# A change to a kernel

A Trainium2 kernel in raw Bass. Each change is traced through the code before it is run; then its result is given, and at the end why.

## The inputs

From the reference program:

~~~python
D_MODEL = 1024
BATCH = 1
SEQ = 512
DEPTH = 1
MEM_LEN = 256
FOX_HEADS = 8
FOX_HEAD_DIM = 64
DSA_HEADS = 8
DSA_HEAD_DIM = 64
IDX_HEADS = 8
IDX_DIM = 64
MEM_HEADS = 4
MEM_HEAD_DIM = 128
BRANCH_WIDTH = 512
N_BRANCHES = 3
D_FF = 2816
ROPE_THETA = 10000.0
Q_BLOCK = 128
TOPK_MAX = 256
EPS = 1e-6
SPLIT_SIZES = (
    BRANCH_WIDTH, BRANCH_WIDTH, BRANCH_WIDTH,
    FOX_HEADS,
    BRANCH_WIDTH, DSA_HEAD_DIM, DSA_HEAD_DIM,
    IDX_HEADS * IDX_DIM, IDX_DIM, IDX_HEADS,
    BRANCH_WIDTH,
    N_BRANCHES * D_MODEL,
)
SPLIT_POINTS = tuple(int(v) for v in np.cumsum(SPLIT_SIZES)[:-1])
D_IN = int(sum(SPLIT_SIZES))
D_MIX = D_MODEL
C_CONV = D_MIX // 2
C_POOL = D_MIX - C_CONV
CONV_HEADS = 8
CONV_WIDTH = 31
POOL_WINDOWS = (2, 4, 8, 16)
N_POOL_GROUPS = len(POOL_WINDOWS)
POOL_GROUP = C_POOL // N_POOL_GROUPS
D_IN_2 = 2 * C_CONV + C_POOL
D_FF_2 = ((8 * D_MODEL // 3 + 255) // 256) * 256
RMS_EPS = 1e-6
LN_EPS = 1e-5
_drawn_inputs = setup_inputs
def setup_inputs(seed=0):
    out = dict(first_inputs(seed))
    for name, value in second_inputs(seed + 1).items():
        if name != "x":
            out[name + "_2"] = value
    return out
def setup_inputs(seed=0):
    import zlib
    import numpy as np
    out = dict(_drawn_inputs(seed))
    spreads = {}
    factors = {'ffn1_norm': 4.72,
     'mix_norm': 4.511,
     'mem_norm': 8.0,
     'fox_q_norm': 8.0,
     'fox_k_norm': 8.0,
     'dsa_q_norm': 8.0,
     'dsa_k_norm': 8.0,
     'mem_q_norm': 8.0,
     'mem_k_norm': 8.0,
     'ffn2_norm': 6.614,
     'b_in_2': 38.186,
     'b_dw_2': 20.163,
     'ln_g_2': 84.683,
     'ln_b_2': 200.0,
     'g_mix_2': 8.0,
     's_pool_2': 8.0,
     'g_ffn_2': 8.0}
    for name, (base, spread) in spreads.items():
        noise = np.random.default_rng([zlib.crc32(name.encode()), seed]).standard_normal(out[name].shape)
        drawn = base * np.exp(spread * noise) if base else spread * noise
        out[name] = __import__('jax').numpy.asarray(drawn.astype(out[name].dtype))
    for name, factor in factors.items():
        out[name] = (out[name] * factor).astype(out[name].dtype)
    return out
~~~

## The kernel

This version passes the check below. Parts that the changes do not touch are left out, as marked.

~~~python
from contextlib import ExitStack
import numpy as np
import concourse.bass as bass
from concourse import mybir
ALU = mybir.AluOpType
ACT = mybir.ActivationFunctionType
F32 = mybir.dt.float32
F32R = mybir.dt.float32r
I32 = mybir.dt.int32
P = 128
D = 1024
S = 512
MEM = 256
DK = D // P
# ... lines 15 to 30 left out
TURN_RAD = float(2 * np.pi)
# ... lines 32 to 36 left out
IN_STEPS = (["ik"] + ["fq"] * 4 + ["fk"] * 4 + ["iq", "mq", "iq", "dq"] + ["fv", "km", "vm", "dq"] * 3
# ... lines 38 to 42 left out
U_IN = U_DN1 + N_DN
U_BR = U_IN + N_IN
# ... lines 45 to 47 left out
U_IN2 = U_DN2 + N_DN
U_WO2 = U_IN2 + N_IN2
# ... lines 50 to 66 left out
WINDOW_OF = (3, 2, 1, 0)
# ... lines 68 to 71 left out
ITEMS = ([("idx", h, q, (q + 1) * P) for q in range(1, QB) for h in range(HEADS)]
# ... lines 73 to 76 left out
PAIRS, IDX_PAIRS = len(ITEMS) // 2, N_IDX // 2
# ... lines 78 to 80 left out
FILLS = ([14, 14, 20] + [{"idx": 12, "fox": 10, "dsa": 10, "mem": 8}[ITEMS[2 * p][0]] for p in range(PAIRS)]
# ... lines 82 to 85 left out
def gate_steps():
    done, out = 0, []
    for n, k in enumerate(FILLS):
# ... lines 89 to 93 left out
LAST_READ = [next(n for n in range(len(FILLS)) if sum(FILLS[:n + 1]) >= GATE_MM * (GATES - 1) + 3 * k + 3) - FLUSH
             for k in range(DK)]
def build(nc, T):
    ctx = ExitStack()
    with ctx:
# ... lines 99 to 111 left out
        xh = at("input_high", [P, DK, S], F32R)
        xl = at("input_low", [P, DK, S], F32R)
# ... lines 114 to 153 left out
        rstd = at("token_factor", [P, S], F32)
# ... lines 155 to 163 left out
        eps = at("epsilons", [P, 4], F32)
# ... lines 165 to 186 left out
        sq_high = [at(f"square_high{i}", [P, S], F32R, big + (42 + i) * K2) for i in range(2)]
        sq_low = [at(f"square_low{i}", [P, S], F32R, t_at + (3 + i) * K2) for i in range(2)]
        bd_r = at("ones_by_head_rounded", [P, P], F32R, big + 27 * K2 + 1024)
        ones_r = at("ones_rounded", [P, P], F32R, big + 27 * K2 + 1536)
# ... lines 191 to 193 left out
        sel_at = [None, 0, 2 * P, 5 * P]
        bank = [ctx.enter_context(nc.psum_tensor(f"bank{i}", [P, S], F32)) for i in range(8)]
        sems = {}
        def sem(name):
            if name not in sems:
                sems[name] = ctx.enter_context(nc.semaphore(name))
            return sems[name]
        raw_loaded = [sem(f"raw_loaded{i}") for i in range(RING)]
        high_done, low_done, unit_done = sem("high_done"), sem("low_done"), sem("unit_done")
        t_in, sq_in, halves = [tiles[i] for i in (0, 1, 2, 5)], tiles[3:5], tiles[6:8]
# ... lines 204 to 210 stand in the diff
        NORM = ("fq", "fk", "dk", "dq", "mq", "km")
        ROPE = ("iq", "ik", "dq", "dk")
        TURN = ("fv", "vm", "ik", "dk")
        INPUTS = ("ffn1", "mix", "ffn2", "mix2", "ffn3", "final")
        NORMS = ("ffn1", "mix", "mem", "ffn2", "mix2", "ln", "ffn3", "final")
        def fed(name, m):
            return INPUTS.index(name) * DK + m + 1
        def added(name, m):
            return fed(name, m) - DK
        def squares(name):
# ... lines 221 to 223 left out
        def upto_step(steps, kinds, j):
            return sum(k in kinds for k in steps[:j + 1])
        def chunk_of(steps, j):
            return steps[:j].count(steps[j])
        def tokens(kind):
            return MEM if kind in ("km", "vm") else S
        def heads(kind):
            return 1 if kind in ("mq", "km") else 2
# ... lines 232 to 235 left out
        norm_banks = bank[2:4]
# ... lines 237 to 239 left out
            return (fq, dq, mq)[c // 4][:, c % 4, :]
        def chunk_parts(c):
            return (och[:, c - 8, :], ocl[:, c - 8, :]) if c >= 8 else (xh[:, c, :], xl[:, c, :])
        SPLITS = {}
        for c in range(8):
            SPLITS.setdefault(LAST_READ[c] + 1, []).append(c)
        for c in range(8, 12):
            end = max(p for p in range(IDX_PAIRS, PAIRS) if chunk_id(2 * p) == c) + WEIGH_LAG
            SPLITS.setdefault(max(end, LAST_READ[DK - 1] + 2), []).append(c)
        LAST = max(SPLITS) + 1
# ... lines 250 to 255 stand in the diff
            return [g for g in range(GATES) if GATE_STEP[g] + 1 == n]
        def stacked_part(c, b, s):
            return stacked[s * BLOCK:(s + 1) * BLOCK, STACK * (c - 1) + b, TAPS - s:TAPS - s + S]
        def glu_part(c, b):
            return glu[b * BLOCK:(b + 1) * BLOCK, c, TAPS - 1:]
        block = ctx.enter_context(nc.Block())
        @block.sync
        def _(sp):
            sp.dma_start(raw[:, 0, :], T["weights"][0]).then_inc(raw_loaded[0], 16)
            sp.dma_start(vec[:, :], T["vectors"]).then_inc(sem("vectors_loaded"), 16)
# ... lines 266 to 275 left out
            def weights(first, end):
                with sp.Fori(first, end) as i:
                    for s in range(RING):
                        sp.wait_ge(unit_done, i * RING + (s - RING + 1))
                        sp.dma_start(raw[:, s, :], T["weights"][bass.ds(i * RING + s, 1)].rearrange("a p n -> p (a n)")
                                     ).then_inc(raw_loaded[s], 16)
            weights(1, U_IN2 // RING)
            for u in range(U_IN2 // RING * RING, U_WO2 // RING * RING + 2 * RING):
                sp.wait_ge(unit_done, u - RING + 1)
                sp.dma_start(raw[:, u % RING, :], T["weights"][u]).then_inc(raw_loaded[u % RING], 16)
                for c in STACKED:
                    if u == U_IN2 + 2 * c + 6:
# ... lines 288 to 297 left out
        def _(pool):
# ... lines 299 to 323 left out
            low_parts(2, U_IN + 2)
            add_squares("mix")
            for j in range(2, len(IN_STEPS) + 2):
                low_part(U_IN + j)
                m = j - MEM_STEP - 4
# ... lines 329 to 332 left out
                if IN_STEPS[i] in NORM:
                    k, n = upto_step(IN_STEPS, NORM, i), tokens(IN_STEPS[i])
                    pool.wait_ge(sem("in_square_high"), k)
                    pool.tensor_tensor(sq_low[k % 2][:, 0:n], sq_in[k % 2][:, 0:n], sq_high[k % 2][:, 0:n].bitcast(F32),
                                       ALU.subtract).then_inc(sem("in_square_low"), 1)
            for g in range(GATES):
                low_part(gate_unit(g) + 2)
                pool.wait_ge(sem("gates_out"), g + 1)
                pool.tensor_tensor(gate_slot(g), gate_slot(g), rstd[:, :], ALU.mult).then_inc(sem("gates_scaled"), 1)
            low_parts(U_BR + 2, U_GU2 + 2)
            add_squares("ffn2")
            low_parts(U_GU2 + 2, U_IN2 + 2)
            add_squares("mix2")
            low_parts(U_IN2 + 2, U_GU3 + 2)
            add_squares("ffn3")
            low_parts(U_GU3 + 2, UNITS)
            add_squares("final")
        @block.tensor
        def _(pe):
            def products(out, u, k, rh, rl, start, stop):
                w = slice(k * P, (k + 1) * P)
# ... lines 354 to 364 stand in the diff
                    if first and m == held[0]:
                        pe.wait_ge(sem(held[1]), held[2])
                    mm = products(bank[m][:, :], u, m, rh, rl, bool(first), False)
                mm.then_inc(unit_done, 1)
            def spread_last(name, u, first, second):
                pe.wait_ge(low_done, u + 2)
                for m in range(DK):
                    mm = products(bank[m][:, :], u, m, *first, False, False)
                    if m == DK - 1:
                        mm.then_inc(unit_done, 1)
                    mm = products(bank[m][:, :], u + 1, m, *second, False, True)
                    mm.then_inc(sem(f"{name}_gathered") if m < DK - 1 else unit_done, 1)
            def pair_start(name, u0, out0, out1):
                for k in range(DK + 3):
                    for unit, out, c in ((u0, out0, k), (u0 + 1, out1, k - 3)):
                        if not 0 <= c < DK:
                            continue
                        if c == 0:
                            pe.wait_ge(low_done, unit + 1)
                        if unit == u0:
                            pe.wait_ge(sem("input_low"), fed(name, c))
                            if c == 0 and name != "ffn1":
                                pe.wait_ge(sem("residual_added"), added(name, 1))
                        mm = products(out, unit, c, xh[:, c, :], xl[:, c, :], c == 0, c == DK - 1)
                        if c == DK - 1:
                            mm.then_inc(unit_done, 1)
                sums(name)
# ... lines 392 to 405 left out
            def gate_up(name, feed, u0):
                pair_start(feed, u0, bank[0][:, :], bank[1][:, :])
                spread_factor(feed)
                project(u0 + 2, bank[2][:, :], xh, xl, u0 + 3)
                project(u0 + 3, bank[3][:, :], xh, xl, u0 + 4)
                with pe.Fori(1, FC // 2) as i:
                    for c in range(2):
                        pe.wait_ge(sem(f"{name}_banks"), i * 2 + (c - 1))
                        for g in range(2):
                            project(u0 + 2 * c + g, bank[2 * c + g][:, :], xh, xl, i * 4 + (u0 + 2 * c + g + 1))
            def down(name, feed, u0):
                pe.wait_ge(sem(f"{feed}_factor"), 1)
                pe.wait_ge(sem(f"{name}_split"), 3)
                for f in range(2):
                    spread_unit(u0 + f, hh[:, f, :], hl[:, f, :], u0 + f + 1, first=(4, 5, 6, 7, 0, 1, 2, 3) if f == 0 else (), held=(0, f"{name}_banks", FC))
                pe.wait_ge(sem(f"{name}_split"), FC)
                with pe.Fori(0, (FC - 6) // 4) as i:
                    for c in range(4):
                        f = bass.ds(i * 4 + (c + 2), 1)
                        spread_unit(u0 + 2 + c, hh[:, f, :].rearrange("p a n -> p (a n)"),
                                    hl[:, f, :].rearrange("p a n -> p (a n)"), i * 4 + (u0 + c + 3))
                pe.wait_ge(sem(f"{name}_split"), FC + 1)
# ... lines 428 to 433 stand in the diff
                    if j == 2:
                        pair_start("mix", U_IN, proj[0][:, :], proj[1][:, :])
                    if j < n_steps:
                        n = tokens(IN_STEPS[j])
                        if j >= 3:
                            pe.wait_ge(sem("in_taken"), j - 2)
                        if IN_STEPS[j] == "km" and chunk_of(IN_STEPS, j) == 0:
                            pe.wait_ge(sem("mem_low"), DK)
# ... lines 442 to 465 stand in the diff
                            if k > 2:
                                pe.wait_ge(sem("in_turned_out"), k - 2)
                            lo = HD if kind in ("ik", "dk") else 0
                            for b in range(n // P):
                                mm = pe.transpose(bank[4 + k % 2][:, b * P:b * P + P - lo],
                                                  t_in[i % 4][lo:P, b * P:(b + 1) * P], ident[lo:P, lo:P])
                            mm.then_inc(sem("in_turned"), 1)
                    if j == 4:
                        pe.wait_ge(sem("forget_logs"), 1)
                        pe.wait_ge(sem("triangle_loaded"), 16)
                        for b in range(QB):
# ... lines 477 to 485 stand in the diff
                                           start=True, stop=True)
                        mm.then_inc(sem("norm_sum"), 1)
                    if j == MEM_STEP + 12:
                        pe.wait_ge(sem("norm_inverse"), nth("mem"))
                        for b in range(MEM // P):
                            mm = pe.matmul(bank[6][:, b * P:(b + 1) * P], root[:, 1, b:b + 1].to_broadcast([P, P]),
                                           ident[:, :], start=True, stop=True)
                        mm.then_inc(sem("norm_spread"), 1)
            gate_up("g1", "ffn1", U_GU1)
            down("g1", "ffn1", U_DN1)
# ... lines 496 to 503 stand in the diff
                                pe.wait_ge(low_done, u + 1)
                                if g >= 2:
                                    pe.wait_ge(sem("gates_out"), g - 1)
                            w = slice(k * P, (k + 1) * P)
                            mm = pe.matmul(bank[g % 2][:, :], (wl if part == 1 else wh)[:, u % RING, w],
                                           (xl if part == 2 else xh)[:, k, :],
                                           start=(k == 0 and part == 0), stop=(k == DK - 1 and part == 2))
                            if k == DK - 1 and part == 2:
                                mm.then_inc(unit_done, 1)
                            elif g == GATES - 1 and part == 2:
# ... lines 514 to 516 left out
            def fill(n):
                for _ in range(n):
                    next(filler, None)
            stepped(fill)
# ... lines 521 to 585 left out
            pe.wait_ge(sem("in_taken"), len(IN_STEPS))
            pe.wait_ge(sem("in_normed"), upto_step(IN_STEPS, NORM, 99))
            pe.wait_ge(sem("in_roped"), upto_step(IN_STEPS, ROPE, 99))
            pe.wait_ge(sem("in_turned_out"), upto_step(IN_STEPS, TURN, 99))
            pe.wait_ge(sem("shared_keys"), 32)
            pe.wait_ge(sem("mask_rounded"), 1)
            def branch(m, n):
# ... lines 593 to 596 left out
                for k in range(BK):
# ... lines 598 to 602 left out
                    rh, rl, o = ((xh, xl, 0), (xh, xl, 4), (och, ocl, 0))[n]
                    mm = products(bank[3 * (m % 2) + n][:, :], U_BR + b // DK, b % DK,
                                  rh[:, o + k, :], rl[:, o + k, :], k == 0, k == BK - 1)
                    if b % DK == DK - 1:
                        mm.then_inc(unit_done, 1)
                    elif n == 2 and k == BK - 1:
                        mm.then_inc(sem("branches_even"), 1)
            for p in range(PAIRS + WEIGH_LAG):
# ... lines 611 to 619 left out
                fill(FILLS[FLUSH + p])
# ... lines 621 to 664 left out
            def ln_sums():
# ... lines 666 to 668 left out
                pe.wait_ge(sem("in2_taken"), len(IN2_STEPS) - 2)
# ... lines 670 to 672 left out
            def pool_half(first, end):
                for b in range(first, end):
                    u, (k, m) = U_WO2 + b // DK, POOL_HALF[b]
                    if b % DK == 0:
                        pe.wait_ge(low_done, u + 1)
                    if m in (2, 4, 0):
                        pe.wait_ge(sem("mixed_low"), DK - k)
                    if m == 4 and k == 7:
                        pe.wait_ge(sem("pool_out"), 4)
                    if m == 0 and k == 7:
                        pe.wait_ge(sem("ln_scaled"), 4)
                    mm = products(bank[m][:, :], u, b % DK, wo2_high[:, k, :], wo2_low_pool[:, k - 4, :], k == 7, False)
                    if b % DK == DK - 1:
                        mm.then_inc(unit_done, 1)
            pair_start("mix2", U_IN2, proj[0][:, :], proj[1][:, :])
            for j in range(2, len(IN2_STEPS)):
                if j >= 3:
                    pe.wait_ge(sem("in2_taken"), j - 2)
                if j == 2:
                    spread_factor("mix2")
                project(U_IN2 + j, proj[j % 3][:, :], xh, xl, U_IN2 + j + 1)
                if j in CONV_AFTER:
                    conv_taps(CONV_AFTER[j])
                if j == 10:
                    pool_map(0)
            pool_map(1)
            ln_sums()
            pe.wait_ge(sem("in2_taken"), len(IN2_STEPS))
            pool_half(0, 4)
            pool_map(2)
            pool_map(3)
            pool_half(4, DK)
            pe.wait_ge(sem("ln_squares_added"), 3)
            for b in range(QB):
# ... lines 707 to 728 left out
        def _(act):
            def high(u, i=None):
                wait, trip = (lambda c: c) if i is None else (lambda c: i * 4 + c), u // RING + 1
                act.wait_ge(raw_loaded[u % RING], 16 * trip if i is None else i * 16 + 16 * trip)
                if u >= RING or i is not None:
                    act.wait_ge(unit_done, wait(u - RING + 1))
# ... lines 735 to 738 left out
            def feed_chunk(name, gain, m):
                if gain:
                    act.activation(xh[:, m, :], h[:, m, :], ACT.Copy, scale=v(gain, m)).then_inc(sem("input_high"), 1)
                act.activation(tiles[m][:, :], h[:, m, :], ACT.Square).then_inc(sem("input_square"), 1)
            def feed_root(name, src, n=QB, count=D, bias=0):
                act.wait_ge(sem("norm_sum"), nth(name))
                act.activation(root[:, 0, 0:n], src[:, 0:n], ACT.Sqrt, bias=eps[:, bias:bias + 1], scale=1.0 / count
# ... lines 746 to 751 left out
            def take_gates(n, cast=True):
                for g in gates_at(n):
                    if cast:
                        after(gate_unit(g))
                    act.wait_ge(unit_done, gate_unit(g) + 1)
                    act.copy(gate_slot(g), bank[g % 2][:, :]).then_inc(sem("gates_out"), 1)
            def stepped():
                n_steps = len(IN_STEPS)
                for j in range(n_steps + FLUSH):
                    take_gates(j - n_steps - FLUSH)
                    if j < n_steps:
                        after(U_IN + j)
                        if j == 0:
                            feed_root("mix", bank[4])
                        kind, n = IN_STEPS[j], tokens(IN_STEPS[j])
                        if kind in NORM:
                            k = upto_step(IN_STEPS, NORM, j)
                            act.wait_ge(sem("in_taken"), j + 1)
                            if k > 2:
                                act.wait_ge(sem("in_summed"), k - 2)
# ... lines 772 to 784 stand in the diff
                        act.wait_ge(sem("act_own"), 2)
                        act.activation(forget[:, 1], forget[:, 1], ACT.Exp, scale=-1.0).then_inc(sem("act_own"), 1)
                        act.wait_ge(sem("act_own"), 3)
                        act.activation(forget[:, 1], forget[:, 1], ACT.Ln, bias=eps[:, 3:4]
                                       ).then_inc(sem("forget_ln"), 1)
                    m = j - MEM_STEP
                    if 0 <= m < DK:
                        act.wait_ge(sem("mem_loaded"), 16)
                        act.activation(mem_h[:, m, :], mem_in[:, m, :], ACT.Copy, scale=v("mem_norm", m)
                                       ).then_inc(sem("mem_high"), 1)
                    if 0 <= m - 1 < DK:
                        act.wait_ge(sem("mem_low"), m)
                        act.activation(mem_in[:, m - 1, :], mem_in[:, m - 1, :], ACT.Square
# ... lines 798 to 803 stand in the diff
                        act.wait_ge(sem("in_taken"), i + 1)
                        if kind in NORM:
                            act.wait_ge(sem("in_normed"), upto_step(IN_STEPS, NORM, i))
                        if k > 2:
                            act.wait_ge(sem("in_roped"), k - 2)
                        half = HD // 2
                        for to in range(0, HD if kind in ("dk", "ik") else P, half):
                            of = to + (half if to % HD == 0 else -half)
                            mm = act.copy(halves[k % 2][to:to + half, :], t_in[i % 4][of:of + half, :])
                        mm.then_inc(sem("in_rotated"), 1)
# ... lines 814 to 816 left out
                    for t, step in ((ki, 0), (kd, IN_STEPS.index("dk"))):
                        if j == step + 4:
                            act.wait_ge(sem("in_roped"), upto_step(IN_STEPS, ROPE, step))
# ... lines 820 to 839 left out
            def rotary_tables():
# ... lines 841 to 844 left out
                act.activation(cos[:, :], turns[:, :], ACT.Sin, bias=eps[:, 2:3], scale=-1.0
# ... lines 846 to 871 left out
            feed("mix", "mix_norm", U_IN - 1)
            stepped()
            def bias(hd):
                act.dma_start(fbias[hd % 4][:, :], T["forget_sums"][hd, :].partition_broadcast(P)
                              ).then_inc(sem(f"bias_loaded{hd % 4}"), 16)
            act.wait_ge(sem("in_normed"), upto_step(IN_STEPS, NORM, 99))
            act.wait_ge(sem("in_roped"), upto_step(IN_STEPS, ROPE, 99))
            act.wait_ge(sem("in_turned"), upto_step(IN_STEPS, TURN, 99))
            act.wait_ge(sem("forget_stored"), 16)
            for hd in range(4):
                bias(hd)
# ... lines 883 to 889 left out
            for p in range(LAST):
# ... lines 891 to 893 left out
                for n in (2 * p, 2 * p + 1):
# ... lines 895 to 901 left out
                    elif n < len(ITEMS):
# ... lines 903 to 905 left out
                        if kind == "fox" and q == 0 and hd in (2, 4):
                            bias(hd + 2)
                            bias(hd + 3)
                        act.activation(soft[n % 4][:, 0:ext], soft[n % 4][:, 0:ext], ACT.Exp, scale=-1.0,
                                       bias=stat[:, 0, c:c + 1], accum_out=stat[:, 1, c:c + 1]).then_inc(sem("exped"), 1)
# ... lines 911 to 916 left out
                for n in (2 * p, 2 * p + 1):
                    if N_IDX <= n < len(ITEMS):
                        ext, c = ITEMS[n][3], n % 4
                        act.wait_ge(sem("sum_inverse"), n - N_IDX + 1)
                        act.activation(soft[c][:, 0:ext], soft[c][:, 0:ext], ACT.Copy, scale=stat[:, 2, c:c + 1]
                                       ).then_inc(sem("probs"), 1)
                for c in SPLITS.get(p, ()):
# ... lines 924 to 926 left out
                    elif c == DK - 1:
                        act.wait_ge(unit_done, U_BR)
# ... lines 929 to 957 left out
            feed("mix2", "g_mix_2", U_IN2 - 1)
# ... lines 959 to 963 left out
            def take_conv(c):
                act.wait_ge(sem("taps_gathered"), c)
                act.activation(conv[:, c, :], conv_bank[:, :], ACT.Identity, bias=v("b_dw_2", c)
                               ).then_inc(sem("conv_done"), 1)
            def map_out(i):
                g = WINDOW_OF[i]
                act.wait_ge(sem("pool_mapped"), i + 1)
                act.activation(ymix_pool[:, g, :], maps[i % 2][:, :], ACT.Copy, scale=v("s_pool_2", g)
# ... lines 972 to 979 left out
            for j, kind in enumerate(IN2_STEPS):
                c = chunk_of(IN2_STEPS, j)
                if not (j and IN2_STEPS[j - 1] == "s" and chunk_of(IN2_STEPS, j - 1) in STACKED):
                    after(U_IN2 + j)
                if j == 0:
                    feed_root("mix2", bank[4])
                if kind == "s":
                    act.wait_ge(sem("in2_taken"), j + 1)
                    act.activation(sig[:, c % 2, :], sig[:, c % 2, :], ACT.Sigmoid, bias=v("b_in_2", 4 + c)
                                   ).then_inc(sem("glu_sigmoid"), 1)
                    if c in STACKED:
                        after(U_IN2 + j + 1)
                        stack(c)
                if kind == "p":
                    act.wait_ge(sem("in2_taken"), j + 1)
                    act.activation(pool_in[:, c, PADW:], pool_in[:, c, PADW:], ACT.Identity,
                                   bias=v("b_in_2", 8 + WINDOW_OF[c])).then_inc(sem("pool_biased"), 1)
# ... lines 997 to 1008 left out
            feed_root("ln", bank[1], count=4 * P, bias=1)
            after(U_WO2 + 1)
            for c in range(4):
                act.wait_ge(sem("ln_scaled"), c + 1)
                act.activation(ymix[:, c, :], ymix[:, c, :], ACT.Silu, bias=v("ln_b_2", c)).then_inc(sem("ln_out"), 1)
# ... lines 1014 to 1025 left out
        def _(dve):
# ... lines 1027 to 1031 left out
            def low(name, gain, m):
                dve.wait_ge(sem("input_high"), fed(name, m))
                dve.scalar_tensor_tensor(out=xl[:, m, :], in0=h[:, m, :], scalar=v(gain, m),
                                         in1=xh[:, m, :].bitcast(F32), op0=ALU.mult, op1=ALU.subtract
                                         ).then_inc(sem("input_low"), 1)
            def inverse(name, n=QB):
                dve.wait_ge(sem("norm_root"), nth(name))
                dve.reciprocal(root[:, 1, 0:n], root[:, 0, 0:n]).then_inc(sem("norm_inverse"), 1)
# ... lines 1040 to 1049 left out
            def factor(name):
# ... lines 1051 to 1053 left out
                dve.tensor_copy(rstd[:, :], bank[5][:, :]).then_inc(sem(f"{name}_factor"), 1)
                dve.wait_ge(sem(f"{name}_factor"), 1)
            def feed(name, gain, gathered, u_last, share, parts=True):
                for m in range(DK):
                    if m < DK - 1:
                        dve.wait_ge(sem(f"{gathered}_gathered"), m + 1)
                    else:
                        dve.wait_ge(unit_done, u_last + 1)
                    dve.scalar_tensor_tensor(out=h[:, m, :], in0=bank[m][:, :], scalar=share,
                                             in1=h[:, m, :], op0=ALU.mult, op1=ALU.add
# ... lines 1064 to 1068 left out
            def gate_up(name, u0):
                dve.sem_inc(sem(f"{name}_split"), 1)
                with dve.Fori(0, FC // 2) as i:
                    for c in range(2):
                        one = i * 2 + (c + 1)
                        dve.wait_ge(unit_done, i * 4 + (u0 + 2 * c + 1))
                        dve.tensor_tensor(tiles[c][:, :], bank[2 * c][:, :], rstd[:, :], ALU.mult
                                          ).then_inc(sem(f"{name}_gate"), 1)
                        dve.wait_ge(unit_done, i * 4 + (u0 + 2 * c + 2))
                        dve.wait_ge(sem(f"{name}_split"), one)
                        dve.tensor_tensor(tiles[2 + c][:, :], bank[2 * c + 1][:, :], rstd[:, :], ALU.mult
# ... lines 1080 to 1082 left out
                        dve.tensor_tensor(tiles[2 + c][:, :], tiles[2 + c][:, :], tiles[c][:, :], ALU.mult
# ... lines 1084 to 1089 left out
            def stepped():
                n_steps = len(IN_STEPS)
                for j in range(n_steps + FLUSH):
                    if j - MEM_STEP == 12:
                        inverse("mem", MEM // P)
                    if j < n_steps:
                        n = tokens(IN_STEPS[j])
                        i = j - 4
                        if i >= 0:
                            for kinds, name in ((TURN, "turned"), (NORM, "normed"), (ROPE, "roped")):
                                if IN_STEPS[i] in kinds:
                                    dve.wait_ge(sem(f"in_{name}"), upto_step(IN_STEPS, kinds, i))
                        dve.wait_ge(unit_done, U_IN + j + 1)
                        dve.tensor_tensor(t_in[j % 4][:, 0:n], proj[j % 3][:, 0:n],
                                          (mem_rstd if n == MEM else rstd)[:, 0:n], ALU.mult
                                          ).then_inc(sem("in_taken"), 1)
                    i = j - 1
                    if 0 <= i < n_steps and IN_STEPS[i] in TURN:
                        kind, n, c = IN_STEPS[i], tokens(IN_STEPS[i]), chunk_of(IN_STEPS, i)
                        k = upto_step(IN_STEPS, TURN, i)
# ... lines 1110 to 1116 left out
                        else:
# ... lines 1118 to 1120 left out
                            ins.then_inc(sem("forget_in"), 1)
                            dve.tensor_scalar(iw[:, :, :], src[:, :, HEADS:2 * HEADS],
                                              HEADS ** -0.5 * HD ** -0.5, None, ALU.mult
                                              ).then_inc(sem("in_turned_out"), 1)
                    i = j - 2
                    if 0 <= i < n_steps and IN_STEPS[i] in NORM:
                        kind, n, c = IN_STEPS[i], tokens(IN_STEPS[i]), chunk_of(IN_STEPS, i)
                        m = HD if kind == "dk" else P
                        t = t_in[i % 4][0:m, 0:n]
                        out = {"fq": fq, "fk": fk, "mq": mq, "km": km}[kind][:, c, :] if kind[0] != "d" else t
# ... lines 1131 to 1136 stand in the diff
                                                 ).then_inc(sem("in_normed"), 1)
                    i = j - 3
                    if i >= 0 and IN_STEPS[i] in ROPE:
                        k, kind, c = upto_step(IN_STEPS, ROPE, i), IN_STEPS[i], chunk_of(IN_STEPS, i)
                        m = HD if kind in ("dk", "ik") else P
                        t = t_in[i % 4][0:m, :]
                        out = {"iq": iq[:, c, :], "dq": dq[:, c, :], "ik": ki[0:HD, :], "dk": kd[0:HD, :]}[kind]
                        dve.wait_ge(sem("in_rotated"), k)
                        dve.tensor_tensor(halves[k % 2][0:m, :], halves[k % 2][0:m, :], sin[0:m, :], ALU.mult)
# ... lines 1146 to 1157 stand in the diff
                                                 in0=forget[:, 0].rearrange("p b h -> p (b h)"), scalar=0.0,
                                                 in1=forget[:, 1].rearrange("p b h -> p (b h)"),
                                                 op0=ALU.min, op1=ALU.subtract).then_inc(sem("forget_logs"), 1)
                    if j == 5:
                        dve.wait_ge(sem("forget_summed"), 1)
                        dve.tensor_scalar(cum[0:HEADS, :], bank[6][0:HEADS, :], -1.0, None, ALU.mult).then_inc(sem("forget_out"), 1)
                    m = j - MEM_STEP
                    if 0 <= m < DK:
                        dve.wait_ge(sem("mem_high"), m + 1)
                        dve.scalar_tensor_tensor(out=mem_l[:, m, :], in0=mem_in[:, m, :], scalar=v("mem_norm", m),
                                                 in1=mem_h[:, m, :].bitcast(F32), op0=ALU.mult, op1=ALU.subtract
# ... lines 1169 to 1173 left out
            for c, val in enumerate((EPS, LN_EPS, float(np.pi / 2), 1.0)):
                dve.memset(eps[:, c:c + 1], val).then_inc(sem("eps_set"), 1)
            dve.wait_ge(sem("vectors_loaded"), 16)
            for name, scale in (("fox_q_norm", HD ** -0.5), ("dsa_q_norm", HD ** -0.5), ("mem_q_norm", P ** -0.5)):
                own(dve.tensor_scalar(v(name), v(name), scale, None, ALU.mult))
# ... lines 1179 to 1186 left out
            own(dve.tensor_scalar(ang[:, :], turns[:, :], v("inv_freq"), None, ALU.mult))
            own(dve.tensor_scalar(turns_raw[:, :], ang[:, :], 1.0 / TURN_RAD, ROUNDER, ALU.mult, ALU.add))
            own(dve.tensor_scalar(turns[:, :], turns_raw[:, :], -ROUNDER, None, ALU.add))
            for part in TURN_PARTS:
                own(dve.scalar_tensor_tensor(out=ang[:, :], in0=turns[:, :], scalar=-part, in1=ang[:, :],
                                             op0=ALU.mult, op1=ALU.add))
# ... lines 1193 to 1195 left out
            for to in range(0, P, HD):
                half = slice(to, to + HD // 2)
                dve.tensor_scalar(sin[half, :], sin[half, :], -1.0, None, ALU.mult).then_inc(sem("sine_signed"), 1)
            feed("mix", "mix_norm", "g1", U_IN - 1, 0.5)
            factor("mix")
            dve.wait_ge(sem("sine_signed"), P // HD)
            dve.tensor_copy(bd_r[:, :], bd[:, :]).then_inc(sem("ones_rounded"), 1)
            dve.tensor_copy(ones_r[:, :], ones[:, :]).then_inc(sem("ones_rounded"), 1)
# ... lines 1204 to 1206 left out
            def search(r):
# ... lines 1208 to 1210 left out
                if r == ROUNDS - 1:
                    own(dve.tensor_scalar(kept(q), kept(q), TAKEN / 2, MASKED, ALU.is_gt, ALU.mult))
# ... lines 1213 to 1227 left out
            def normalise(n):
# ... lines 1229 to 1232 left out
                dve.reciprocal(stat[:, 2, c:c + 1], stat[:, 1, c:c + 1]).then_inc(sem("sum_inverse"), 1)
            dve.wait_ge(sem("in_roped"), upto_step(IN_STEPS, ROPE, 99))
            dve.wait_ge(sem("in_normed"), upto_step(IN_STEPS, NORM, 99))
            dve.wait_ge(sem("in_turned_out"), upto_step(IN_STEPS, TURN, 99))
            dve.tensor_copy(mask_r[:, :], cmask[:, S - P:S]).then_inc(sem("mask_rounded"), 1)
            pending = []
            for p in range(LAST + 1):
                for n in (2 * p, 2 * p + 1):
                    if n < N_IDX:
                        kind, hd, q, ext = ITEMS[n]
                        dve.wait_ge(sem("relu_done"), n + 1)
                        dve.scalar_tensor_tensor(out=kept(q), in0=soft[n % 4][:, 0:ext], scalar=iw[:, q, hd:hd + 1],
                                                 in1=kept(q) if hd else cmask[:, S - ext:S],
                                                 op0=ALU.mult, op1=ALU.add).then_inc(sem("idx_added"), 1)
# ... lines 1247 to 1265 left out
            for m in range(DK):
                dve.wait_ge(sem("gate_ready"), 3 * (m + 1))
                if m % 2:
                    dve.wait_ge(unit_done, U_BR + (12 * m + 11) // DK + 1)
                else:
                    dve.wait_ge(sem("branches_even"), m // 2 + 1)
                for n in range(3):
                    ins = dve.tensor_tensor(tiles[n][:, :], bank[3 * (m % 2) + n][:, :], gate_slot(n * DK + m),
                                            ALU.mult)
# ... lines 1275 to 1285 left out
            dve.wait_ge(unit_done, U_DN2 + 18)
# ... lines 1287 to 1289 left out
            for b in range(CONV_BLOCKS):
                o = VEC_COLS["w_taps_2"][0] + b * TAP_GROUPS
                dve.tensor_tensor(diagonals[:, b, :, :],
                                  ident_stack[:, :].unsqueeze(1).to_broadcast([P, TAP_GROUPS, BLOCK]),
                                  vec[:, o:o + TAP_GROUPS].unsqueeze(2).to_broadcast([P, TAP_GROUPS, BLOCK]), ALU.mult)
# ... lines 1295 to 1301 left out
            feed("mix2", "g_mix_2", "g2", U_IN2 - 1, 0.5)
            factor("mix2")
            def windows(i):
# ... lines 1305 to 1315 left out
                own(dve.tensor_tensor(src[:, PADW:2 * PADW], src[:, PADW:2 * PADW], vec[:, o:o + PADW], ALU.mult))
                dve.tensor_tensor(pooled[g][:, 0:PADW], src[:, PADW:2 * PADW], pool_in[:, g, PADW:2 * PADW],
                                  ALU.subtract)
                dve.scalar_tensor_tensor(out=pooled[g][:, PADW:], in0=src[:, 2 * PADW:], scalar=1.0 / width,
                                         in1=pool_in[:, g, 2 * PADW:], op0=ALU.mult, op1=ALU.subtract
                                         ).then_inc(sem("pooled"), 1)
            def taps():
                for c, count in DVE_TAPS.items():
                    for k in range(count):
                        w, src, total = v("w_dw_2", c * TAPS + k), glu[:, c, k:k + S], tap_sums[c][:, :]
                        if k == 0:
                            ins = dve.tensor_scalar(total, src, w, v("b_dw_2", c), ALU.mult, ALU.add)
                        else:
                            ins = dve.scalar_tensor_tensor(out=conv[:, c, :] if k == count - 1 else total, in0=src,
                                                           scalar=w, in1=total, op0=ALU.mult, op1=ALU.add)
# ... lines 1331 to 1336 left out
                dve.wait_ge(sem("taps_summed"), 2)
                dve.wait_ge(sem("taps_gathered"), 1)
                dve.tensor_tensor(conv[:, 1, :], conv[:, 1, :], conv_bank[:, :], ALU.add).then_inc(sem("taps_merged"), 1)
            def pool_low(i):
                g = WINDOW_OF[i]
                dve.wait_ge(sem("mixed_high"), i + 1)
                dve.tensor_tensor(wo2_low_pool[:, g, :], ymix_pool[:, g, :], wo2_high[:, 4 + g, :].bitcast(F32), ALU.subtract
                                  ).then_inc(sem("mixed_low"), 1)
            conv_taps, done = taps(), 0
            for j, kind in enumerate(IN2_STEPS):
                c = chunk_of(IN2_STEPS, j)
                out = {"a": tiles[c % 2][:, :], "s": sig[:, c % 2, :], "p": pool_in[:, c, PADW:]}[kind]
                dve.wait_ge(unit_done, U_IN2 + j + 1)
                dve.tensor_tensor(out, proj[j % 3][:, :], rstd[:, :], ALU.mult).then_inc(sem("in2_taken"), 1)
                if kind == "s":
                    if c:
                        next(conv_taps)
                        next(conv_taps)
                        done += 2
                    dve.wait_ge(sem("glu_sigmoid"), c + 1)
                    dve.scalar_tensor_tensor(out=glu[:, c, TAPS - 1:], in0=tiles[c % 2][:, :],
                                             scalar=v("b_in_2", c), in1=sig[:, c % 2, :],
                                             op0=ALU.add, op1=ALU.mult).then_inc(sem("glu_done"), 1)
                    dve.wait_ge(sem("glu_done"), c + 1)
                if kind == "p":
                    if c == 3:
                        pool_low(0)
# ... lines 1364 to 1378 left out
            for c in range(4):
                dve.scalar_tensor_tensor(out=conv[:, c, :], in0=bank[0][:, :], scalar=-1.0 / (4 * P),
                                         in1=conv[:, c, :], op0=ALU.mult, op1=ALU.add
# ... lines 1382 to 1388 left out
            for c in range(4):
                dve.wait_ge(sem("centred"), c + 1)
                dve.scalar_tensor_tensor(out=ymix[:, c, :], in0=conv[:, c, :], scalar=v("ln_g_2", c),
                                         in1=bank[0][:, :], op0=ALU.mult, op1=ALU.mult
# ... lines 1393 to 1404 left out
            for m in range(DK):
                dve.scalar_tensor_tensor(out=out_t[:, m, :], in0=h[:, m, :], scalar=v("g_final_2", m),
                                         in1=bank[5][:, :], op0=ALU.mult, op1=ALU.mult
# ... lines 1408 to 1502 left out
~~~

## The check

Each version is built for the chip and then run in the instruction-level simulator with its race detector on. The run must end, and the outputs must be finite and agree with the reference within bounds. A version can fail by a data race, a semaphore race, a deadlock, NaN or inf, wrong values, a read of memory that it has not written, or a refusal by the build. The simulator fills memory that was never written with NaN and refuses most reads of bytes that still belong to an earlier tile.

## Change 1, to the kernel above

~~~diff
--- before.py
+++ after.py
@@ -204,7 +204,7 @@
         soft, probs_t, cum = [*tiles[2:5], tiles[8]], tiles[5:7], tiles[8]
         fbias = [tiles[0], tiles[1], cos, sin]
         score_banks = bank[2:5]
-        proj = [bank[0], bank[1], bank[7]]
+        proj = [bank[1], bank[0], bank[7]]
         pooled = tiles[4:8]
         ln_sq = [tiles[0][:, :], tiles[1][:, :], tiles[2][:, :], tiles[3][:, :]]
         tap_sums, conv_bank, maps = {0: bank[2], 1: bank[4]}, bank[6], [bank[5], bank[4]]
@@ -250,6 +250,7 @@
         POOL_SQUARES = 5
         MEM_STEP = 0
         SEARCH0 = HEADS // 2
+        HEAD_SUMS_BEHIND = 2
         def gate_unit(g):
             return U_IN + len(IN_STEPS) + g
         def gates_at(n):
@@ -354,11 +355,14 @@
                 pe.matmul(out, wh[:, u % RING, w], rh, start=start, stop=False)
                 pe.matmul(out, wl[:, u % RING, w], rh, start=False, stop=False)
                 return pe.matmul(out, wh[:, u % RING, w], rl, start=False, stop=stop)
-            def project(u, out, rh, rl, low_at, n=S):
+            def project(u, out, rh, rl, low_at, n=S, inside=None, behind=None):
                 pe.wait_ge(low_done, low_at)
                 for k in range(DK):
                     mm = products(out, u, k, rh[:, k, 0:n], rl[:, k, 0:n], k == 0, k == DK - 1)
-                mm.then_inc(unit_done, 1)
+                    if k == DK - 1:
+                        mm.then_inc(unit_done, 1)
+                    if k == behind:
+                        inside()
             def spread_unit(u, rh, rl, low_at, first=(), held=(None,)):
                 pe.wait_ge(low_done, low_at)
                 for m in first or range(DK):
@@ -428,6 +432,19 @@
                 for f in range(FC - 4, FC - 2):
                     spread_unit(u0 + f, hh[:, f, :], hl[:, f, :], u0 + f + 1)
                 spread_last(name, u0 + FC - 2, (hh[:, FC - 2, :], hl[:, FC - 2, :]), (hh[:, FC - 1, :], hl[:, FC - 1, :]))
+            def head_sums(i):
+                kind, n = IN_STEPS[i], tokens(IN_STEPS[i])
+                if kind in NORM:
+                    k = upto_step(IN_STEPS, NORM, i)
+                    if k == 1:
+                        pe.wait_ge(sem("ones_rounded"), 2)
+                    pe.wait_ge(sem("in_square_low"), k)
+                    if k > 2:
+                        pe.wait_ge(sem("in_normed"), k - 2)
+                    group = (bd_r if heads(kind) == 2 else ones_r)[:, :]
+                    pe.matmul(norm_banks[k % 2][:, 0:n], group, sq_high[k % 2][:, 0:n], start=True, stop=False)
+                    pe.matmul(norm_banks[k % 2][:, 0:n], group, sq_low[k % 2][:, 0:n], start=False, stop=True
+                              ).then_inc(sem("in_summed"), 1)
             def stepped(fill):
                 n_steps = len(IN_STEPS)
                 for j in range(2, n_steps + FLUSH):
@@ -442,24 +459,17 @@
                         if j == 2:
                             spread_factor("mix")
                         rh, rl = (mem_h, mem_l) if n == MEM else (xh, xl)
-                        project(U_IN + j, proj[j % 3][:, 0:n], rh, rl, U_IN + j + 1, n)
+                        project(U_IN + j, proj[j % 3][:, 0:n], rh, rl, U_IN + j + 1, n,
+                                inside=lambda: head_sums(j - 2), behind=HEAD_SUMS_BEHIND)
                     else:
-                        fill(FILLS[j - n_steps])
+                        fill(3 * (HEAD_SUMS_BEHIND + 1))
+                        if j - 2 < n_steps:
+                            head_sums(j - 2)
+                        fill(FILLS[j - n_steps] - 3 * (HEAD_SUMS_BEHIND + 1))
                     for i in ((0, 1) if j == 2 else (j - 1,)):
                         if i >= n_steps:
                             continue
                         kind, n = IN_STEPS[i], tokens(IN_STEPS[i])
-                        if kind in NORM:
-                            k = upto_step(IN_STEPS, NORM, i)
-                            if k == 1:
-                                pe.wait_ge(sem("ones_rounded"), 2)
-                            pe.wait_ge(sem("in_square_low"), k)
-                            if k > 2:
-                                pe.wait_ge(sem("in_normed"), k - 2)
-                            group = (bd_r if heads(kind) == 2 else ones_r)[:, :]
-                            pe.matmul(norm_banks[k % 2][:, 0:n], group, sq_high[k % 2][:, 0:n], start=True, stop=False)
-                            pe.matmul(norm_banks[k % 2][:, 0:n], group, sq_low[k % 2][:, 0:n], start=False, stop=True
-                                      ).then_inc(sem("in_summed"), 1)
                         if kind in TURN:
                             k = upto_step(IN_STEPS, TURN, i)
                             pe.wait_ge(sem("in_taken"), i + 1)
@@ -477,9 +487,8 @@
                             mm = pe.matmul(bank[6][0:HEADS, b * P:S], forget[:, 0, b, :], tri[:, 0:S - b * P],
                                            start=(b == 0), stop=(b == QB - 1))
                         mm.then_inc(sem("forget_summed"), 1)
-                    if j == 6:
+                    if j == MEM_STEP + 11:
                         pe.wait_ge(sem("forget_out"), 1)
-                    if j == MEM_STEP + 11:
                         pe.wait_ge(sem("squares_added"), squares("mix") + DK - 1)
                         for b in range(MEM // P):
                             mm = pe.matmul(bank[6][:, b:b + 1], mem_in[:, 0, b * P:(b + 1) * P], ones[:, 0:1],
@@ -496,8 +505,8 @@
             def gate_products():
                 for g in range(GATES):
                     u = gate_unit(g)
-                    if g == 0:
-                        pe.wait_ge(sem("in_taken"), len(IN_STEPS))
+                    if g < 2:
+                        pe.wait_ge(sem("in_taken"), len(IN_STEPS) - 2 * (g == 0))
                     for k in range(DK):
                         for part in range(3):
                             if k == 0 and part == 0:
@@ -772,13 +781,6 @@
                             act.activation(sq_in[k % 2][:, 0:n], t_in[j % 4][:, 0:n], ACT.Square)
                             act.activation(sq_high[k % 2][:, 0:n], t_in[j % 4][:, 0:n], ACT.Square
                                            ).then_inc(sem("in_square_high"), 1)
-                    i = j - 1
-                    if 0 <= i < n_steps and IN_STEPS[i] in NORM:
-                        kind, n = IN_STEPS[i], tokens(IN_STEPS[i])
-                        k = upto_step(IN_STEPS, NORM, i)
-                        act.wait_ge(sem("in_summed"), k)
-                        act.activation(norm_banks[k % 2][:, 0:n], norm_banks[k % 2][:, 0:n], ACT.Sqrt, bias=eps[:, 0:1],
-                                       scale=float(heads(kind)) / P).then_inc(sem("in_rooted"), 1)
                     if j == 2:
                         act.wait_ge(sem("forget_in"), 1)
                         act.activation(forget[:, 1], forget[:, 0], ACT.Abs).then_inc(sem("act_own"), 1)
@@ -798,6 +800,13 @@
                                        ).then_inc(sem("mem_square"), 1)
                     if m == 11:
                         feed_root("mem", bank[6], MEM // P)
+                    i = j - 1
+                    if 0 <= i < n_steps and IN_STEPS[i] in NORM:
+                        kind, n = IN_STEPS[i], tokens(IN_STEPS[i])
+                        k = upto_step(IN_STEPS, NORM, i)
+                        act.wait_ge(sem("in_summed"), k)
+                        act.activation(norm_banks[k % 2][:, 0:n], norm_banks[k % 2][:, 0:n], ACT.Sqrt, bias=eps[:, 0:1],
+                                       scale=float(heads(kind)) / P).then_inc(sem("in_rooted"), 1)
                     i = j - 2
                     if 0 <= i < n_steps and IN_STEPS[i] in ROPE:
                         kind, k = IN_STEPS[i], upto_step(IN_STEPS, ROPE, i)
@@ -1131,6 +1140,9 @@
                         gain = ({"f": "fox_", "d": "dsa_", "m": "mem_", "k": "mem_"}[kind[0]]
                                 + ("k" if kind == "km" else kind[1]) + "_norm")
                         k = upto_step(IN_STEPS, NORM, i)
+                        dve.wait_ge(sem("in_rooted"), k)
+                        root_k = norm_banks[k % 2][:, 0:n]
+                        dve.reciprocal(root_k, root_k).then_inc(sem("in_inverse"), 1)
                         dve.wait_ge(sem("in_inverse"), k)
                         dve.scalar_tensor_tensor(out=out, in0=t, scalar=v(gain)[0:m],
                                                  in1=norm_banks[k % 2][0:m, 0:n], op0=ALU.mult, op1=ALU.mult
@@ -1146,12 +1158,6 @@
                         own(dve.tensor_tensor(t, t, cos[0:m, :], ALU.mult))
                         dve.tensor_tensor(out, t, halves[k % 2][0:m, :], ALU.add).then_inc(sem("in_roped"), 1)
                     m = j - MEM_STEP
-                    i = j - 1
-                    if 0 <= i < n_steps and IN_STEPS[i] in NORM:
-                        k, n = upto_step(IN_STEPS, NORM, i), tokens(IN_STEPS[i])
-                        dve.wait_ge(sem("in_rooted"), k)
-                        root_k = norm_banks[k % 2][:, 0:n]
-                        dve.reciprocal(root_k, root_k).then_inc(sem("in_inverse"), 1)
                     if j == 2:
                         dve.wait_ge(sem("forget_ln"), 1)
                         dve.scalar_tensor_tensor(out=forget[:, 0].rearrange("p b h -> p (b h)"),
~~~

### Trace

1. The diff, hunk by hunk.
- `proj` becomes banks 1, 0, 7. It is shared by the "mix" and "mix2" projections.
- `HEAD_SUMS_BEHIND = 2` is new.
- `project` gains `inside`, called after chunk 2.
- `head_sums(i)` takes over the norm sums: banks 2 and 3, `in_square_low`, `in_normed`, `in_summed`.
- The PE `stepped` calls it for step j-2 inside project j. The tail splits `fill` around it.
- The `forget_out` wait moves from j=6 to j=11.
- Gate 0 waits for `in_taken` len-2 and gate 1 for len.
- ACT's `Sqrt` of step j-1 moves behind the forget and memory work.
- DVE's reciprocal moves from step j-1 to the norm at j-2.

2. Step count. By width: fq, fk, fv, dq, iq, mq, km, vm at 4 each, plus ik and dk, gives 34. The rope code reads `IN_STEPS[i]` at i=j-3 with no upper test, so FLUSH=3 fits.

3. Are the gate banks free? Step 31 has 31%3=1, bank 0. Step 32 is bank 7. Step 33 has 33%3=0, bank 1. Gate 0 writes bank 0 after `in_taken` 32, which covers step 31. Gate 1 writes bank 1 after 34, covering step 33. Meanwhile DVE may read bank 1 while gate 0 writes bank 0, and those are separate banks.

4. Does `pair_start` in swapped banks overwrite a residual? It waits `residual_added >= added(name, 1)`, which is 2 for "mix", before either unit's first product. Both banks 0 and 1 have been read, so the swap is harmless there, and likewise for mix2.

5. First trips of `stepped`. Project 2 calls `head_sums(0)`; ik is not in NORM, so nothing is emitted. Project 3 calls `head_sums(1)`, fq, k=1, bank 3. It waits `ones_rounded` 2, which DVE raises before its stepped part, and `in_square_low` 1, coming from Pool after ACT trip 1's squares, which wait for `in_taken` 2. ACT trip 2 finishes the forget logs and then waits `in_summed` 1 from project 3. DVE trip 2 needs `forget_ln`, which ACT issues before that root. DVE trip 3 takes step 3, then waits `in_rooted` 1. No circle.

6. A middle trip, j. PE project j sums step j-2 and needs its squares (ACT trip j-2) and `in_normed` k-2, a step no later than j-4, from DVE trip j-2 at the latest. ACT trip j waits for the sums of step j-1, inside project j+1. Does that project need something later from ACT? Its weights are unit j+1. `feed("mix", "mix_norm", U_IN - 1)` on ACT and Pool's loop starting at `U_IN + 2` indicate a cast two units ahead, so that cast is ACT trip j-1. Its `in_taken` bound is j-1. ACT's square reuse waits `in_summed` k-2, at most step j-2, done before `in_taken` j+1. This closes.

7. Norm banks. `Sqrt` follows `in_summed` k, the reciprocal follows `in_rooted` k, and the scale multiply waits `in_inverse` k. The next PE write of that bank waits `in_normed` for that k. Writers and readers of one bank are serial. The interleaved `start=True` falls in bank 2 or 3 while the projection accumulates in 0, 1 or 7; the Trainium skill's PSUM page limits the bit clearing to the written bank, so the open sum survives. `t_in[j % 4]` is rewritten only after norm and rope of step j-4.

8. Memory statistics. At j=11 PE waits `forget_out`, then writes bank 6; the previous bank 6 reader is DVE at trip 5. No printed write to bank 6 falls between j=4 and j=11. ACT trip 11 runs `feed_root("mem")` first, met by PE after project 11, then waits for sums of step 10 in project 12. DVE trip 12 starts with the mem inverse, which needs only that root. PE waits `norm_inverse` after project 12. Had the root stayed ahead it would still resolve; as moved it closes too. Step 14 is the first km, later than the spread.

9. Tail. j=34: 9 gate products, sums of step 32, 5 more. j=35: 9 more (23 in all), the call `head_sums(33)`, then 5. Gate 0 has 8*3=24 products, so gate 1's wait for 34 is emitted after `head_sums(33)`. It needs DVE trip 33's take, whose waits are for step 29. The first fill needs `in_taken` 32 and unit 34's low part; ACT trip 32 casts it before its root of step 31, met in project 33. At j=36 there are no sums and fill gets 9+11=20. Totals are unchanged, so `GATE_STEP` still holds.

10. Second user of `proj`: "mix2". The steps are four a, four s, four p: 12. Step 9 is proj[0], now bank 1. Step 10 is proj[1], now bank 0. `ln_sums` holds the line `pe.wait_ge(sem("in2_taken"), len(IN2_STEPS) - 2)`, i.e. 10, covering steps 0 to 9. DVE's centring reads `bank[0]` scaled by -1/(4P), so the layer sum goes to bank 0. Formerly step 9 was its last tenant and 10 sufficed; now step 10 is, and needs 11. By this line alone DVE could still be reading bank 0.

11. Does another dependency order it? The sum reads all four `conv` chunks, so it needs chunk 0 and the merge of chunk 1, both made on DVE in its own stream. The printed s steps advance `conv_taps` by 2 only for c=1,2,3, six calls, and keep `done` for later use. The rest therefore lies in the p steps or after them. If it ends after the take of step 10, the conv wait already implies `in2_taken` 11. The lines that place the last tap, and the other waits of `ln_sums`, are left out. `pool_map(1)` also stands first and needs a DVE product from a p step. The `pe.wait_ge(sem("in2_taken"), len(IN2_STEPS))` that follows protects only `pool_half`.

12. Weighing. The stepped part shows no cycle, no shared bank and no unwritten read; sums and norms keep their values, and all new operands are the old ones. The riskiest access is the layer sum into bank 0 at count 10. Its printed bound is one short, yet its operands come from DVE taps that are mostly outstanding after the last s step and are plausibly finished only after step 10 is taken. The line `done += 2` with six calls is the best printed evidence. The forecast is a narrow pass; if it fails, it would be a data race on bank 0 in the second mixer.

Verdict before the run: it passes the check (chance of passing: 54 in 100).

### Result

The version failed with a data race.

~~~text
PsumBankConflict: PSUM bank conflict (core 0): PE WRITE(bank0) and the earlier DVE READ(bank0) both use PSUM bank 0, partitions 0-31, and nothing orders them: the earlier instruction is DVE instruction #922 and engine PE is only synchronized with DVE instructions through #921.
Prior Instruction I-9869 : DVE TensorTensor wait:S[unit_done]>=221 out=[dt.float32@pool_in_84_set+1072:[[2112, 128], [1, 512]]] in=[dt.float32@bank0_set:[[512, 128], [1, 512]], dt.float32@token_factor_92_set:[[512, 128], [1, 512]]] op=AluOpType.mult  update:S[in2_taken]++1
Current Instruction I-5445 :  PE Matmult wait:S[in2_taken]>=10 out=[dt.float32@bank0_set:[[512, 128], [1, 512]]] in=[dt.float32@conv_out_80_set:[[2048, 128], [1, 512]], dt.float32@ones_89_set:[[128, 128], [1, 128]]] start_tensor_calc=True stop_tensor_calc=False tile_size=(128, 128) tile_position=(0, 0) 
~~~

## Trying a fix

Step 10 found this: DVE instruction #922, waiting `unit_done` 221, takes "mix2" step 10 from bank 0, while PE's layer sum waits only `in2_taken` 10. PE is ordered through #921. The swapped `proj` moved this tenant; the wait in `ln_sums` must count 11.

~~~diff
--- before.py
+++ after.py
@@ -676,5 +676,5 @@
                 pe.wait_ge(sem("taps_merged"), 1)
                 pe.wait_ge(sem("conv_done"), 2)
-                pe.wait_ge(sem("in2_taken"), len(IN2_STEPS) - 2)
+                pe.wait_ge(sem("in2_taken"), len(IN2_STEPS) - 1)
                 for c in range(4):
                     mm = pe.matmul(bank[0][:, :], ones[:, :], conv[:, c, :], start=(c == 0), stop=(c == 3))
~~~

Count 11 includes the take of step 10, the last projection reader of bank 0. That take needs `unit_done` 221 from project 10, which PE issues before `ln_sums`, and PE is already ordered behind #921, so the longer wait closes no circle. Bank 1 now has its last tenant one step earlier, which only relaxes its bound. The remaining risk is a later fault that this stop hid; a pass is likely. Chance of passing: 91 in 100.

The patched version passed the check.

The pass confirms that the count of 11 closes the bank 0 conflict, with no cycle and no second fault in the simulator; the patched version was not run on a chip. The patch cures the fault. It keeps the swapped `proj` and gives up only the overlap of the layer sum with the take of step 10. Restoring the old `proj` would also give bank 0 back to step 9 in "mix2", but it would take back the swap, and gate 0 would again have to wait for all of `len(IN_STEPS)`, since step 33 would be in bank 0. No run tested another hunk alone.

## Why change 1 failed

The message gives the rule: a PE write and a DVE read of one PSUM bank and quadrant (here bank 0, partitions 0-31) must be ordered. Before the change bank 0's last tenant was step 9, which a count of 10 covered.

A chip could give a wrong result if the two overlap: the Trainium skill's PSUM page says a TensorE write and a VectorE read in one bank and quadrant raise a collision error, with mostly wrong data for the reader.

The trace in hindsight. Step 10 found the exact pair and the short count. Step 11 then talked it away: it supposed that the convolution taps end after step 10's take, from "six calls" and `done += 2`, and step 12 called that "plausibly finished". No printed line places the last tap behind step 10, so the suspicion was never closed. The run answers it: the waits for `taps_merged` and `conv_done` stand before the reported matmul, and PE is still ordered only through #921, so neither of them covers the take of step 10. Letting an unproved ordering outweigh a printed count turned a found race into a forecast of a pass.

Step 4's "likewise for mix2" holds for what it asks, the start of that phase. The fault lies at the end of the phase, which step 10 takes up.

Step 3 counts correctly for the first mixer, where the gate waits were adapted to 32 and 34. That adaptation, `len(IN_STEPS) - 2 * (g == 0)`, points to the need for a matching edit in `ln_sums`. No hunk of the change makes one; the patched version does.

To carry over. When a list of rotating PSUM banks is permuted, take every phase that indexes it, find the last step held by each bank, and compare it with the count that the bank's next writer waits for. A short count is harmless only if some other wait in the code orders that last read before the write; until such a wait is found, treat the count as a fault.
